# A change to a kernel

A Trainium2 kernel in Tile. Each change is traced through the code before it is run; then its result is given, and at the end why.

## The inputs

From the reference program:

~~~python
D_MODEL = 1024
BATCH = 1
SEQ = 256
DEPTH = 2
GRID_W = 64
HEAD_DIM = 64
ROPE_THETA = 10000.0
NEG_INF = -1e30
LN_EPS = 1e-5
A_HEADS = 8
A_KV_HEADS = 2
A_WINDOW = 128
A_BLOCK = 128
B_HEADS = 8
B_KH = 8
B_KW = 16
B_QW = 16
C_HEADS = 4
C_VDIM = 2 * HEAD_DIM
C_BLOCK = 128
D_WIDTH = 512
D_BLOCKS = 8
D_CONV = 4
LRU_C = 8.0
N_BRANCH = 4
BRANCH_W = 512
PEER_HEADS = 8
PEER_KEYS = 128
PEER_N = PEER_KEYS * PEER_KEYS
PEER_QDIM = 256
PEER_TOPK = 16
PEER_CHUNK = 128
ALPHA = (2.0 * DEPTH) ** 0.25
BETA = (8.0 * DEPTH) ** -0.25
A_Q = A_HEADS * HEAD_DIM
A_KV = A_KV_HEADS * HEAD_DIM
B_QKV = B_HEADS * HEAD_DIM
C_QK = C_HEADS * 2 * HEAD_DIM
C_V = C_HEADS * C_VDIM
GATE_COLS = N_BRANCH * D_MODEL
IN_SPLITS = (A_Q, A_KV, A_KV, B_QKV, B_QKV, B_QKV, C_QK, C_QK, C_V, D_WIDTH, D_WIDTH, GATE_COLS)
IN_COLS = A_Q + 2 * A_KV + 3 * B_QKV + 2 * C_QK + C_V + 2 * D_WIDTH + GATE_COLS
kernel_name = 'hybrid_gated_encoder'
~~~

The reference program's inputs, by name, type and shape:

~~~text
x: float32 [1, 256, 1024]
c: float32 [1, 1024]
w_ada: float32 [2, 1024, 6144]
b_ada: float32 [2, 6144]
w_in: float32 [2, 1024, 8960]
b_gate: float32 [2, 4096]
a_sink: float32 [2, 8]
b_rpb: float32 [2, 8, 15, 31]
c_lambda: float32 [2, 4, 64]
c_norm_g: float32 [2, 512]
d_conv_w: float32 [2, 4, 512]
d_conv_b: float32 [2, 512]
d_wa: float32 [2, 2, 8, 64, 64]
d_ba: float32 [2, 2, 512]
d_wx: float32 [2, 2, 8, 64, 64]
d_bx: float32 [2, 2, 512]
d_lam: float32 [2, 2, 512]
w_branch: float32 [2, 4, 512, 1024]
w_out: float32 [2, 1024, 1024]
ln_g: float32 [2, 2, 1024]
ln_b: float32 [2, 2, 1024]
p_wq: float32 [2, 1024, 2048]
p_subkeys: float32 [2, 8, 2, 128, 128]
p_u: float32 [2, 16384, 1024]
p_v: float32 [2, 16384, 1024]
~~~

## The kernel

This version passes the check below. Parts that the changes do not touch are left out, as marked.

~~~python
import math
from collections import deque
from contextlib import ExitStack
import numpy as np
import concourse.bass as bass
import concourse.tile as tile
from concourse import mybir
F32 = mybir.dt.float32
F32R = mybir.dt.float32r
BF = mybir.dt.bfloat16
I32 = mybir.dt.int32
U32 = mybir.dt.uint32
AF = mybir.ActivationFunctionType
OP = mybir.AluOpType
AX = mybir.AxisListType.X
DEPTH, T, D = 2, 256, 1024
NC8 = 8
ALPHA = (2.0 * DEPTH) ** 0.25
EPS = 1e-5
NEG = -1e30
P_BADA, P_BG, P_LNG, P_LNB = 0, 96, 160, 192
P_NG, P_CW, P_CB, P_BA, P_BX, P_LAM = 224, 232, 264, 272, 288, 304
NPRM = 320
C_ID, C_PERM, C_IOTA, C_COS, C_SIN, C_MA, C_MB = 0, 128, 256, 384, 640, 896, 1152
NCST = 1216
AQ, AK, AV, BQ, BK, BV, CQ, CK, CV, DX, DG, GATE = 0, 4, 5, 6, 10, 14, 18, 22, 26, 30, 34, 38
class Background:
    def __init__(self, width):
        self.active, self.pending = [None] * width, deque()
    def add(self, make):
        self.pending.append(make)
    def step(self, lane):
        if self.active[lane] is None:
            if not self.pending:
                return None
            self.active[lane] = self.pending.popleft()(lane)
        try:
            return next(self.active[lane])
        except StopIteration:
            self.active[lane] = None
            return 0.0
    def round(self):
        return any([self.step(i) is not None for i in range(len(self.active))])
    def run(self, budget):
        while budget > 0:
            c = self.step(0)
            if c is None:
                return 0.0
            budget -= c
        return -budget
class Job:
    def __init__(self, src=None, mm=None, post=None, func=None, ada=None, pre=None):
        self.src, self.mm, self.post, self.func, self.ada, self.pre = src, mm, post, func, ada, pre
        self.ready = False
def hybrid_encoder(tc, A, stop=None, dump=None):
    nc = tc.nc
    es = ExitStack()
    with es:
        es.enter_context(tc.manual_schedule())
        pp = es.enter_context(tc.tile_pool(name="persist", bufs=1))
        big = es.enter_context(tc.tile_pool(name="big", bufs=1))
        hp = es.enter_context(tc.tile_pool(name="hp", bufs=1))
        st = es.enter_context(tc.tile_pool(name="stream", bufs=2))
        wk = es.enter_context(tc.tile_pool(name="work", bufs=2))
        dr = es.enter_context(tc.tile_pool(name="dram", bufs=1, space=bass.MemoryType.DRAM))
        ps = es.enter_context(tc.tile_pool(name="psum", bufs=1, space=bass.MemoryType.PSUM))
        _body(tc, nc, A, pp, big, hp, st, wk, ps, dr, stop, dump)
def _body(tc, nc, A, pp, big, hp, st, wk, ps, dr, stop, dump):
    V, S, PE = nc.vector, nc.scalar, nc.tensor
    def bank(k, shape, dt=F32, name="bk"):
        return ps.tile(shape, dt, name=f"{name}{k}", tag=f"k{k}")
    prm = pp.tile([128, NPRM], F32, name="prm")
    nc.sync.dma_start(prm, A["prm"])
    xd = dr.tile([128, NC8, T], F32, name="xd")
    mods = [pp.tile([128, 48], F32, name=f"mods{l}") for l in range(DEPTH)]
    sink = pp.tile([128, 16], F32, name="sink")
    lam = pp.tile([128, DEPTH], F32, name="lamv")
    cst = pp.tile([128, 896], F32, name="cst")
    ident, perm, iota = (cst[:, o:o + 128] for o in (C_ID, C_PERM, C_IOTA))
    cos, sin = cst[:, C_COS:C_COS + T], cst[:, C_SIN:C_SIN + T]
    mska = pp.tile([128, 2, 128], BF, name="mska")
    mskb = pp.tile([128, 64], BF, name="mskb")
    idbf = pp.tile([128, 128], BF, name="idbf")
    ones = pp.tile([128, 1], F32, name="ones")
    sp2 = pp.tile([128, 16], F32, name="sp2")
    spn = pp.tile([128, 16], F32, name="spn")
    hba = pp.tile([128, 32], F32, name="hba")
    hbg = pp.tile([128, 64], F32, name="hbg")
    fold = pp.tile([128, 2, 2, NC8], F32, name="fold")
    opsc = pp.tile([128, NC8], F32, name="opsc")
    state = {}
    def make_cact():
        cact = wk.tile([128, D], F32, name="cact", tag="cx", bufs=1)
        nc.sync.dma_start(cact, bass.AP(tensor=A["c"].tensor, offset=A["c"].offset, ap=[[0, 128], [1, D]]))
        for k in range(4):
            x = cact[:, k * T:(k + 1) * T]
            th = wk.tile([128, T], F32, name="silu", tag="t1k", bufs=5)
            S.activation(th, x, AF.Tanh, scale=0.5)
            V.scalar_tensor_tensor(x, th, 1.0, x, op0=OP.add, op1=OP.mult)
            V.tensor_scalar(x, x, 0.5, None, op0=OP.mult)
        state["cact"] = cact
    make_cact()
    def late_setup():
        nc.sync.dma_start(cst, A["cst"][:, :896])
        tmp = big.tile([128, 320], F32, name="masks", tag="gA")
        nc.sync.dma_start(tmp, A["cst"][:, 896:])
        for t, n in ((sink, "a_sink"),):
            nc.sync.dma_start(t, bass.AP(tensor=A[n].tensor, offset=A[n].offset, ap=[[0, 128], [1, 16]]))
        V.tensor_copy(mska, tmp[:, :256].rearrange("p (a b) -> p a b", a=2))
        V.tensor_copy(mskb, tmp[:, 256:])
# ... lines 111 to 114 left out
        lt = big.tile([128, DEPTH, 2, 2, 64], F32, name="lamt", tag="gB0")
        nc.sync.dma_start(lt.rearrange("p l a b d -> p (l a b d)"),
                          bass.AP(tensor=A["c_lambda"].tensor, offset=A["c_lambda"].offset, ap=[[0, 128], [1, DEPTH * 256]]))
        d2 = big.tile([128, DEPTH * 2, 64], F32, name="lamd", tag="gB1")
        V.tensor_tensor(d2, lt.rearrange("p l a b d -> p (l a) b d")[:, :, 0], lt.rearrange("p l a b d -> p (l a) b d")[:, :, 1], op=OP.mult)
        s4 = wk.tile([128, DEPTH, 2], F32, name="lams", tag="tiny")
        V.tensor_reduce(s4.rearrange("p l a -> p (l a)"), d2, AX, OP.add)
        e4 = wk.tile([128, DEPTH, 2], F32, name="lame", tag="tiny")
        S.activation(e4, s4, AF.Exp)
        for l in range(DEPTH):
            V.tensor_tensor(lam[:, l:l + 1], e4[:, l, 0:1], e4[:, l, 1:2], op=OP.subtract)
            V.tensor_scalar(lam[:, l:l + 1], lam[:, l:l + 1], 0.8 - 0.6 * math.exp(-0.3 * l), None, op0=OP.add)
        lm = prm[:, P_LAM:P_LAM + 16]
        w = wk.tile([128, 6, 16], F32, name="sp", tag="tiny")
# ... lines 129 to 144 left out
    def drain():
        while any([b.round() for b in bgs.values()]):
            pass
    def drained(b):
        while b.round():
            pass
    def split_hi(hi, src, scale=1.0):
        S.activation(hi, src, AF.Copy, scale=scale)
    def split_lo(lo, src, hi):
        V.tensor_tensor(lo, src, hi.bitcast(F32), op=OP.subtract)
    def prod(out, whi, wlo, xhi, xlo, n, start=True, stop=True):
        for c in range(n):
            PE.matmul(out, whi(c), xhi(c), start=start and c == 0, stop=False)
            PE.matmul(out, whi(c), xlo(c), start=False, stop=False)
            PE.matmul(out, wlo(c), xhi(c), start=False, stop=stop and c == n - 1)
    def ada_job(l, n):
        def f(raw):
            V.tensor_tensor_reduce(out=raw, in0=raw, in1=state["cact"], scale=1.0,
                                   scalar=prm[:, P_BADA + 48 * l + n:P_BADA + 48 * l + n + 1],
                                   op0=OP.mult, op1=OP.add, accum_out=mods[l][:, n:n + 1])
        return Job(src=A["w_ada"][l, n], ada=f)
    def new_h():
        hi = hp.tile([128, NC8, T], F32R, name="hhi")
        lo = hp.tile([128, NC8, T], F32R, name="hlo")
        return hi, lo
    def stats(r, stp, first, last):
        sq = wk.tile([128, T], F32, name="sq", tag="t1k", bufs=5)
        S.activation(sq, r, AF.Square)
        for i, a in enumerate((r, sq)):
            for t in range(2):
                PE.matmul(stp[:, 2 * i + t:2 * i + t + 1], a[:, t * 128:(t + 1) * 128], ones,
                          start=first and i == 0 and t == 0, stop=last and i == 1 and t == 1, skip_group_check=True)
    def rsqrt(y, v, n):
        w = wk.tile([128, 3, n], F32, name="newton", tag="newton")
        V.tensor_scalar(w[:, 0].bitcast(I32), v.bitcast(I32), -0.5, float(0x5f3759df), op0=OP.mult, op1=OP.add)
        V.tensor_scalar(w[:, 1], v, 0.5, None, op0=OP.mult)
        for k in range(4):
            V.tensor_tensor(w[:, 2], w[:, 0], w[:, 0], op=OP.mult)
            V.tensor_tensor(w[:, 2], w[:, 2], w[:, 1], op=OP.mult)
            V.scalar_tensor_tensor(w[:, 0] if k < 3 else y, w[:, 2], 1.5, w[:, 0], op0=OP.subtract, op1=OP.mult)
    def bcast_col(out, col):
        PE.transpose(out, col.to_broadcast([128, 128]), ident)
    def norm(stp, r, emit):
        w = wk.tile([128, 4, 2], F32, name="lnw", tag="lnw")
        V.tensor_scalar(w[:, 0], stp[:, 0:2], 1.0 / D, None, op0=OP.mult)
        V.tensor_tensor(w[:, 1], w[:, 0], w[:, 0], op=OP.mult)
        V.scalar_tensor_tensor(w[:, 2], stp[:, 2:4], 1.0 / D, w[:, 1], op0=OP.mult, op1=OP.subtract)
        V.tensor_scalar(w[:, 2], w[:, 2], 0.0, EPS, op0=OP.max, op1=OP.add)
        rs = wk.tile([128, 2, 2], F32, name="rs", tag="rs")
        rsqrt(rs[:, 0], w[:, 2], 2)
        V.scalar_tensor_tensor(rs[:, 1], w[:, 0], -1.0, rs[:, 0], op0=OP.mult, op1=OP.mult)
        b = bank(6, [128, 2, T], name="lnb")
        for i in range(2):
            for t in range(2):
                bcast_col(b[:, i, t * 128:(t + 1) * 128], rs[:, i, t:t + 1])
        for m in range(NC8):
            t1 = wk.tile([128, T], F32, name="lnt", tag="t1k", bufs=5)
            V.tensor_tensor(t1, r[:, m], b[:, 0], op=OP.mult)
            V.tensor_tensor(t1, t1, b[:, 1], op=OP.add)
            emit(m, t1)
    def norm_to_h(stp, r, hi, lo, sc, sh, g, b):
        V.tensor_scalar(fold[:, 1, 0], g, ALPHA, None, op0=OP.mult)
        V.tensor_scalar(fold[:, 1, 1], b, ALPHA, None, op0=OP.mult)
        V.tensor_scalar(opsc, sc, 1.0, None, op0=OP.add)
# ... lines 209 to 211 left out
        def emit(m, t2):
            h = wk.tile([128, T], F32, name="hf", tag="t1k", bufs=5)
            S.activation(h, t2, AF.Identity, scale=fold[:, 0, 0, m:m + 1], bias=fold[:, 0, 1, m:m + 1])
            split_hi(hi[:, m], h)
            split_lo(lo[:, m], h, hi[:, m])
            S.activation(t2, t2, AF.Identity, scale=fold[:, 1, 0, m:m + 1], bias=fold[:, 1, 1, m:m + 1])
            S.dma_start(xd[:, m], t2)
        norm(stp, r, emit)
    jobs = []
    def start_chunk(m):
        if m == 0:
            state["h"] = new_h()
        hi, lo = state["h"]
        x = state["x"][:, m]
        V.tensor_scalar(opsc[:, m:m + 1], mods[0][:, 8 + m:9 + m], 1.0, None, op0=OP.add)
        h = wk.tile([128, T], F32, name="hf", tag="t1k", bufs=5)
        S.activation(h, x, AF.Identity, scale=opsc[:, m:m + 1], bias=mods[0][:, m:m + 1])
        split_hi(hi[:, m], h)
        split_lo(lo[:, m], h, hi[:, m])
    def start_x():
        x = big.tile([128, NC8, T], F32, name="x0", tag="gB1")
        nc.sync.dma_start(x, A["x"])
        state["x"] = x
    def start_end():
        x = state["x"]
        S.activation(x, x, AF.Copy, scale=ALPHA)
        S.dma_start(xd, x)
    def layer(l):
        pv = lambda o, w=1: prm[:, o:o + w]
        def mix_begin():
            m = big.tile([128, 64, T], F32, name="mixA", tag="gA")
            state["m"] = m
            state["bh"] = big.tile([128, 2, 16, T], F32R, name="mixB", tag="gB0")
            state["gt"] = big.tile([128, 32, T], F32, name="mixG", tag="gB1")
            state["sb"] = 0
            mf = m.rearrange("p a b -> p (a b)")
            state["wblk"] = mf[:, 55 * 256:63 * 256].rearrange("p (k j) -> p k j", k=16)
            nc.sync.dma_start(state["wblk"], A["d_w"][l])
            state["dxp"] = mf[:, 34 * 256:34 * 256 + 4 * 260].rearrange("p (c t) -> p c t", c=4)
            V.memset(state["dxp"][:, :, 0:2], 0.0)
            V.memset(state["dxp"][:, :, 258:259], 0.0)
        def sbank(shape, name):
            state["sb"] ^= 1
            return bank(3 + state["sb"], shape, name=name)
        def w_in_job(n, post):
            def mm(hi, lo):
                out = bank(state["pk"], [128, T], name="main")
                state["pk"] ^= 1
                state["out"] = out
                xh, xl = state["h"]
                prod(out, lambda c: hi[:, c], lambda c: lo[:, c], lambda c: xh[:, c], lambda c: xl[:, c], NC8)
                return out
            return Job(src=A["w_in"][l, n], mm=mm, post=post)
        def rope_post(n, slot, scale):
            def post(out):
                raw = wk.tile([128, T], F32, name="ropex", tag="t1k", bufs=5)
                S.activation(raw, out, AF.Copy, scale=scale)
                def gen(lane):
                    yield 0.0
                    rot = bank(2, [128, T], name="rot")
                    PE.matmul(rot, perm, raw, start=True, stop=True)
                    dst = state["m"][:, slot]
                    V.tensor_tensor(dst, raw, cos, op=OP.mult)
                    t2 = wk.tile([128, T], F32, name="ropet", tag="t1k", bufs=5)
                    V.tensor_tensor(t2, rot, sin, op=OP.mult)
                    V.tensor_tensor(dst, dst, t2, op=OP.add)
                bgs["small"].add(gen)
            return post
        def copy_post(slot, scale=1.0):
            def post(out):
                S.activation(state["m"][:, slot], out, AF.Copy, scale=scale)
            return post
        def v_post(dst):
            def post(out):
                raw = wk.tile([128, T], F32, name="vx", tag="t1k", bufs=5)
                S.activation(raw, out, AF.Copy)
                def gen(lane):
                    yield 0.0
                    p = bank(2, [128, 2, 128], name="vt")
                    for t in range(2):
                        PE.transpose(p[:, t], raw[:, t * 128:(t + 1) * 128], ident)
                    V.tensor_copy(dst(), p)
                bgs["small"].add(gen)
            return post
        def vdst(slot, n, k):
            def f():
                v = state["m"][:, slot:slot + n].rearrange("p a b -> p (a b)").rearrange("p (t e) -> p t e", t=2)
                return v[:, :, k * 128:(k + 1) * 128]
            return f
        def vtok(slot, n):
            return state["m"][:, slot:slot + n].rearrange("p a b -> p (a b)").rearrange("p (t e) -> p t e", t=2)
        def bsplit(src, k, scale=1.0):
            bh = state["bh"]
            split_hi(bh[:, 0, k], src)
            split_lo(bh[:, 1, k], src, bh[:, 0, k])
        def to_keys(e):
            pt = bank(5, [128, 2, T], name="pt")
            for t in range(2):
                for kc in range(2):
                    PE.transpose(pt[:, kc, t * 128:(t + 1) * 128], e[:, t, kc * 128:(kc + 1) * 128], ident)
            pts = wk.tile([128, 2, T], F32, name="pts", tag="pts", bufs=2)
            S.activation(pts, pt, AF.Copy)
            return pts
        def values(o, vsl, pts):
            for kc in range(2):
                PE.matmul(o, vsl(kc), pts[:, kc], start=kc == 0, stop=kc == 1)
        def scores(s, q, k, pb, mask):
            for t in range(2):
                PE.matmul(s[:, t], q[pb:pb + 64, t * 128:(t + 1) * 128], k[pb:pb + 64], start=True, stop=mask is None)
                if mask is not None:
                    mask(s, t)
        def mask_a(s, t):
            PE.matmul(s[:, t, 128 * (1 - t):128 * (2 - t)], idbf, mska[:, t], start=False, stop=True)
        def mask_b(s, t):
            PE.matmul(s[:, t].rearrange("p (a b) -> p a b", a=4), idbf, mskb[:, None, :].to_broadcast([128, 4, 64]), start=False, stop=True)
        def pair(lane, branch, c):
# ... lines 328 to 330 left out
            for g in range(2):
# ... lines 332 to 344 left out
                w = wk.tile([128, 5, 2], F32, name="aw", tag=f"aw{lane}", bufs=2)
                e = wk.tile([128, 2, T], F32, name="e", tag=f"e{lane}", bufs=1)
# ... lines 347 to 371 left out
        def load_bias():
            b = state["m"][:, 39:55].rearrange("p a b -> p (a b)").rearrange("p (t h k) -> p t h k", h=8, t=2)
            state["bias"] = b
            for t in range(2):
                nc.sync.dma_start(b[:, t].rearrange("p h k -> p (h k)"), A["rpb"][l, t])
        def head_c(lane, c):
            m = state["m"]
            e = []
            w = wk.tile([128, 2, 5, 2], F32, name="cw", tag="cw", bufs=2)
            for g in range(2):
# ... lines 382 to 385 left out
                e.append(wk.tile([128, 2, T], F32, name="e", tag=f"e{g}", bufs=1))
# ... lines 387 to 396 left out
            def tail(lane):
                yield 0.0
                o = bank(6 + c % 2, [128, T], name="oc")
                values(o, lambda kc: vtok(26, 4)[:, kc, 128 * c:128 * c + 128], pts)
                od = m[:, 13 + c]
                S.activation(od, o, AF.Copy)
                sq = wk.tile([128, T], F32, name="sqc", tag="t1k", bufs=5)
# ... lines 404 to 408 left out
                ms = wk.tile([128, 2, 2], F32, name="msc", tag="cms", bufs=2)
# ... lines 410 to 415 left out
                ng = wk.tile([128, 1], F32, name="ngc", tag="cng", bufs=2)
# ... lines 417 to 420 left out
        def lru(lane):
# ... lines 422 to 425 left out
            for c in range(4):
                cw = lambda k: pv(P_CW + 16 * l + 4 * k + c)
                V.tensor_scalar(xc[:, c], dxp[:, c, 0:T], cw(0), pv(P_CB + 4 * l + c), op0=OP.mult, op1=OP.add)
                for k in range(1, 4):
# ... lines 430 to 432 left out
            for d in range(2):
                for c in range(4):
# ... lines 435 to 437 left out
                    col = 8 * l + 4 * d + c
                    S.activation(tr[:, c], z[:, 0], AF.Tanh, scale=0.5, bias=hba[:, col:col + 1])
                    S.activation(ti[:, c], z[:, 1], AF.Tanh, scale=0.5, bias=hba[:, 16 + col:16 + col + 1])
                    S.activation(aa[:, c], tr[:, c], AF.Exp, scale=spn[:, col:col + 1], bias=spn[:, col:col + 1])
                    S.activation(tr[:, c], tr[:, c], AF.Tanh, scale=sp2[:, col:col + 1], bias=sp2[:, col:col + 1])
                    V.scalar_tensor_tensor(ti[:, c], ti[:, c], 1.0, xc[:, c], op0=OP.add, op1=OP.mult)
                    yield 1.4
                S.activation(tr, tr, AF.Sqrt)
                yield 1.3
                for c in range(4):
                    V.scalar_tensor_tensor(tr[:, c], aa[:, c], 1.0, tr[:, c], op0=OP.add, op1=OP.mult)
                    V.scalar_tensor_tensor(tr[:, c], tr[:, c], 0.5, ti[:, c], op0=OP.mult, op1=OP.mult)
                    dst = hf[:, c] if d == 0 else ti[:, c]
                    f = (lambda a: a) if d == 0 else (lambda a: a[:, ::-1])
                    V.tensor_tensor_scan(f(dst), f(aa[:, c]), f(tr[:, c]), 0.0, OP.mult, OP.add)
                    if d == 1:
                        V.tensor_tensor(hf[:, c], hf[:, c], ti[:, c], op=OP.add)
                    yield 1.5
            dg = m[:, 30:34]
            S.activation(dg, dg, AF.Gelu_apprx_tanh)
            yield 1.0
            for c in range(4):
                V.tensor_tensor(hf[:, c], hf[:, c], dg[:, c], op=OP.mult)
                bsplit(hf[:, c], 12 + c)
                yield 1.0
        jobs.append(Job(func=mix_begin))
        for c in range(4):
            def dxpost(out, c=c):
                S.activation(state["dxp"][:, c, 2:2 + T], out, AF.Copy)
            jobs.append(w_in_job(DX + c, dxpost))
        for c in range(4):
            jobs.append(w_in_job(DG + c, copy_post(30 + c)))
        jobs.append(Job(func=lambda: bgs["lru"].add(lru)))
        for c in range(4):
            jobs.append(w_in_job(AQ + c, rope_post(AQ + c, c, 0.125)))
        jobs.append(w_in_job(AK, rope_post(AK, 4, 1.0)))
        jobs.append(w_in_job(AV, v_post(vdst(21, 1, 0))))
        def a_ready():
            for c in range(4):
                bgs["attn"].add(lambda lane, c=c: pair(lane, 0, c))
        for c in range(4):
            jobs.append(w_in_job(BQ + c, copy_post(5 + c, 0.125)))
            if c == 1:
                jobs.append(Job(func=a_ready))
        for c in range(4):
            jobs.append(w_in_job(BK + c, copy_post(9 + c)))
        for c in range(4):
            jobs.append(w_in_job(BV + c, v_post(vdst(22, 4, c))))
        for c in range(4):
            jobs.append(w_in_job(CQ + c, rope_post(CQ + c, 13 + c, 0.125)))
            if c == 1:
                def b_ready():
                    drained(bgs["lru"])
                    load_bias()
                    for c in range(4):
                        bgs["attn"].add(lambda lane, c=c: pair(lane, 1, c))
                jobs.append(Job(func=b_ready))
        for c in range(4):
            jobs.append(w_in_job(CK + c, rope_post(CK + c, 17 + c, 1.0)))
        for c in range(4):
            jobs.append(w_in_job(CV + c, v_post(vdst(26, 4, c))))
        def gate_post(k):
            def post(out):
                S.activation(state["gt"][:, k], out, AF.Tanh, scale=0.5, bias=hbg[:, 32 * l + k:32 * l + k + 1])
            return post
        for k in range(32):
            jobs.append(w_in_job(GATE + k, gate_post(k)))
            if k == 3:
                def c_ready():
                    drained(bgs["attn"])
                    def heads(lane):
                        for c in range(4):
                            yield from head_c(lane, c)
                            yield 0.0
                    bgs["attn"].add(heads)
                jobs.append(Job(func=c_ready))
        def merge_begin():
            drain()
            state["mx"] = new_h()
            state["acc"] = None
            state["r"] = state["m"][:, 5:13]
            nc.sync.dma_start(state["r"], xd)
        jobs.append(Job(func=merge_begin))
        def branch_job(m, half):
            def mm(hi, lo):
                out = bank(state["pk"], [128, 2, T], name="main")
                state["pk"] ^= 1
                bh = state["bh"]
                for b in range(2):
                    o = 4 * (2 * half + b)
                    prod(out[:, b], lambda c: hi[:, 4 * b + c], lambda c: lo[:, 4 * b + c],
                         lambda c: bh[:, 0, o + c], lambda c: bh[:, 1, o + c], 4)
                return out
            def post(out):
                gt = state["gt"]
                t = [wk.tile([128, T], F32, name="gm", tag="t1k", bufs=5) for _ in range(2)]
                for b in range(2):
                    V.scalar_tensor_tensor(t[b], gt[:, 8 * (2 * half + b) + m], 1.0, out[:, b], op0=OP.add, op1=OP.mult)
                if half == 0:
                    acc = wk.tile([128, T], F32, name="gacc", tag="t1k", bufs=5)
                    V.tensor_tensor(acc, t[0], t[1], op=OP.add)
                    state["acc"] = acc
                else:
                    acc = state["acc"]
                    V.tensor_tensor(acc, acc, t[0], op=OP.add)
                    V.tensor_tensor(acc, acc, t[1], op=OP.add)
                    xh, xl = state["mx"]
                    split_hi(xh[:, m], acc, scale=0.5)
                    V.scalar_tensor_tensor(xl[:, m], acc, 0.5, xh[:, m].bitcast(F32), op0=OP.mult, op1=OP.subtract)
            return Job(src=A["w_br"][l, m, half], mm=mm, post=post)
        for m in range(NC8):
            for half in range(2):
                jobs.append(branch_job(m, half))
        def out_begin():
            state["st"] = bank(7, [128, 4], name="lnst")
        def out_job(m):
            def mm(hi, lo):
                out = bank(state["pk"], [128, T], name="main")
                state["pk"] ^= 1
                xh, xl = state["mx"]
                prod(out, lambda c: hi[:, c], lambda c: lo[:, c], lambda c: xh[:, c], lambda c: xl[:, c], NC8)
                return out
            def post(out):
                r = state["r"][:, m]
                V.scalar_tensor_tensor(r, out, mods[l][:, 16 + m:17 + m], r, op0=OP.mult, op1=OP.add)
                stats(r, state["st"], m == 0, m == NC8 - 1)
            return Job(src=A["w_out"][l, m], mm=mm, post=post)
        jobs.append(Job(func=out_begin))
        for m in range(NC8):
            jobs.append(out_job(m))
        def ln1():
            state["h"] = new_h()
            hi, lo = state["h"]
            norm_to_h(state["st"], state["r"], hi, lo, mods[l][:, 32:40], mods[l][:, 24:32],
                      pv(P_LNG + 16 * l, 8), pv(P_LNB + 16 * l, 8))
        jobs.append(Job(func=ln1))
        def peer_begin():
            state["GA"] = big.tile([128, 64, T], F32, name="GA", tag="gA")
            sk = big.tile([128, 16, 128], F32, name="subk", tag="gB0")
            nc.sync.dma_start(sk, A["subk"][l])
            state["sk"] = sk
            tk = big.tile([128, 8192], F32, name="topk", tag="gB1")
            o = 0
            def take(shape, dt=F32):
                nonlocal o
                n = int(np.prod(shape))
                a = tk[:, o:o + n]
                o += n
                if dt != F32:
                    a = a.bitcast(dt)
                if len(shape) == 2:
                    return a.rearrange("p (a b) -> p a b", a=shape[0])
                if len(shape) == 3:
                    return a.rearrange("p (a b c) -> p a b c", a=shape[0], b=shape[1])
                return a
# ... lines 593 to 600 left out
            ijg = wk.tile([128, 3, T], F32, name="ijg", tag="cx", bufs=1)
# ... lines 602 to 606 left out
        jobs.append(Job(func=peer_begin))
        def top16(sets):
            for val, vals, idx, rep in sets:
                V.max(vals[:, 0:8], val)
            for val, vals, idx, rep in sets:
                V.match_replace(rep, vals[:, 0:8], val, -3e38)
            for val, vals, idx, rep in sets:
                V.max(vals[:, 8:16], rep)
            for val, vals, idx, rep in sets:
                V.max_index(idx[:, 0:8], vals[:, 0:8], val)
            for val, vals, idx, rep in sets:
                V.max_index(idx[:, 8:16], vals[:, 8:16], rep)
        def scores_gen(k, q):
            def gen(lane):
                tk = state["tk"]
                yield 0.0
                sp = bank(2, [128, 2, 128], name="ssc")
                for t in range(2):
                    PE.matmul(sp[:, t], q[:, t * 128:(t + 1) * 128], state["sk"][:, k], start=True, stop=True)
                s = tk["s"][k]
                S.activation(s, sp, AF.Copy)
                def top(lane):
                    top16([(s[:, t], tk["sv"][t][:, k], tk["si"][t][:, k], tk["rep"][t]) for t in range(2)])
                    yield 2.05
                bgs["topk"].add(top)
            return gen
        def select_gen(t):
# ... lines 634 to 646 left out
            sm = wk.tile([128, 2, 8], F32, name="gsum", tag="tiny")
# ... lines 648 to 676 left out
        def slots(lo, hi):
            out = []
            for a, b, key in ((0, 64, "GA"), (64, 96, "GB0"), (96, 128, "GB1")):
                x, y = max(a, lo), min(b, hi)
                if x < y:
                    out.append(state[key][:, x - a:y - a])
            return out
        def weights_gen():
            NB = 4
            def onehots(t0):
                a = wk.tile([128, NB, 128], F32, name="oha", tag=f"e{t0 // NB % 2}", bufs=1)
                b = wk.tile([128, NB, 128], F32, name="ohb", tag="pts", bufs=2)
                for k in range(NB):
                    t = t0 + k
                    V.tensor_scalar(a[:, k], iota, state["iT"][:, t:t + 1], state["gT"][:, t:t + 1], op0=OP.is_equal, op1=OP.mult)
                    V.tensor_scalar(b[:, k], iota, state["jT"][:, t:t + 1], None, op0=OP.is_equal)
                return a, b
            state["GB0"] = big.tile([128, 32, T], F32, name="GB0", tag="gB0")
            state["GB1"] = big.tile([128, 32, T], F32, name="GB1", tag="gB1")
# ... lines 696 to 718 left out
        def topk_all(lane):
            for t in range(2):
                yield from select_gen(t)
            yield from weights_gen()
        def wq_job(k):
            def mm(hi, lo):
                out = bank(state["pk"], [128, T], name="main")
                state["pk"] ^= 1
                xh, xl = state["h"]
                prod(out, lambda c: hi[:, c], lambda c: lo[:, c], lambda c: xh[:, c], lambda c: xl[:, c], NC8)
                return out
            def post(out):
                q = wk.tile([128, T], F32, name="qf", tag="t1k", bufs=5)
                S.activation(q, out, AF.Copy)
                bgs["small"].add(scores_gen(k, q))
                if k == 15:
                    drained(bgs["small"])
                    bgs["topk"].add(topk_all)
            return Job(src=A["p_wq"][l, k], mm=mm, post=post)
        for k in range(16):
            jobs.append(wq_job(k))
        def u_job(j):
            def mm(hi, lo):
                out = bank(state["pk"], [128, T], name="main")
                state["pk"] ^= 1
                xh, xl = state["h"]
                prod(out, lambda c: hi[:, c], lambda c: lo[:, c], lambda c: xh[:, c], lambda c: xl[:, c], NC8)
                return out
            def post(out):
                while j >= 64 and state["GB0"] is None:
                    bgs["topk"].step(0)
                dst = slots(j, j + 1)[0][:, 0]
                n = state["tok"]
                if n:
                    t = wk.tile([128, T], F32, name="gel", tag="t1k", bufs=5)
                    S.activation(t[:, :n], out[:, :n], AF.Gelu_apprx_tanh)
                    if n < T:
                        S.activation(dst[:, n:], out[:, n:], AF.Gelu_apprx_tanh)
                    V.tensor_tensor(dst[:, :n], dst[:, :n], t[:, :n], op=OP.mult)
                else:
                    S.activation(dst, out, AF.Gelu_apprx_tanh)
                state["jc"] = j + 1
            return Job(src=A["p_u"][l, j], mm=mm, post=post)
        for j in range(128):
            jobs.append(u_job(j))
        def v_begin():
            drain()
            if l + 1 < DEPTH:
                make_cact()
            state["acc4"] = [bank(k, [128, 2, T], name="vacc") for k in range(4)]
            state["pk"] = 0
        jobs.append(Job(func=v_begin))
        def v_job(j):
            def pre():
                src = slots(j, j + 1)[0][:, 0]
                w2 = wk.tile([128, 2, T], F32R, name="wv", tag=f"e{j % 2}", bufs=1)
                split_hi(w2[:, 0], src)
                split_lo(w2[:, 1], src, w2[:, 0])
                state["wv", j] = w2
            def mm(hi, lo):
                w2 = state.pop(("wv", j))
                wh, wl = w2[:, 0], w2[:, 1]
                for m in range(NC8):
                    o = state["acc4"][m // 2][:, m % 2]
                    s0 = j == 0 and m % 2 == 0
                    PE.matmul(o, hi[:, m], wh, start=s0, stop=False, skip_group_check=True)
                    PE.matmul(o, hi[:, m], wl, start=False, stop=False, skip_group_check=True)
                    PE.matmul(o, lo[:, m], wh, start=False, stop=j == 127, skip_group_check=True)
                return None
            return Job(src=A["p_v"][l, j], mm=mm, pre=pre)
        def load_r():
            r = big.tile([128, NC8, T], F32, name="r2", tag="gA")
            nc.sync.dma_start(r, xd)
            state["r"] = r
        for j in range(128):
            jobs.append(v_job(j))
            if l + 1 < DEPTH and j % 2 == 1 and j // 2 < 48:
                jobs.append(ada_job(l + 1, j // 2))
            if j == 110:
                jobs.append(Job(func=load_r))
        def ln2():
            stp = bank(7, [128, 4], name="lnst")
            r = state["r"]
            for m in range(NC8):
                V.scalar_tensor_tensor(r[:, m], state["acc4"][m // 2][:, m % 2], mods[l][:, 40 + m:41 + m], r[:, m],
                                       op0=OP.mult, op1=OP.add)
                stats(r[:, m], stp, m == 0, m == NC8 - 1)
            g, b = pv(P_LNG + 16 * l + 8, 8), pv(P_LNB + 16 * l + 8, 8)
            if l + 1 < DEPTH:
                state["h"] = new_h()
                hi, lo = state["h"]
                norm_to_h(stp, r, hi, lo, mods[l + 1][:, 8:16], mods[l + 1][:, 0:8], g, b)
            else:
                def emit(m, t2):
                    o = wk.tile([128, T], F32, name="of", tag="t1k", bufs=5)
                    S.activation(o, t2, AF.Identity, scale=g[:, m:m + 1], bias=b[:, m:m + 1])
                    nc.sync.dma_start(A["out"][:, m], o)
                norm(stp, r, emit)
        jobs.append(Job(func=ln2))
    state["pk"] = 0
    jobs.append(Job(func=start_x))
    for m in range(NC8):
        jobs.append(ada_job(0, 8 + m))
        jobs.append(ada_job(0, m))
        jobs.append(Job(func=lambda m=m: start_chunk(m)))
    jobs.append(Job(func=start_end))
    jobs.append(Job(func=late_setup))
    a = len(jobs)
    for l in range(DEPTH):
        layer(l)
    rest = [16 + m for m in range(8)] + [24 + m for m in range(24)]
    out, k = jobs[:a], 0
    for i, j in enumerate(jobs[a:]):
        out.append(j)
        if j.src is not None and j.mm is not None and k < len(rest) and i % 2 == 1:
            out.append(ada_job(0, rest[k]))
            k += 1
    jobs = out
    if stop is not None:
        jobs = jobs[:stop(jobs)]
    if dump is not None:
        state["dump"] = dump
    srcs = [j for j in jobs if j.src is not None]
    nload = nsplit = 0
    NRAW, LOOK = 3, 2
    raws, splits = {}, {}
    def load(n):
        nonlocal nload
        while nload < min(n, len(srcs)):
            r = st.tile([128, NC8, 128], F32, name="raw", tag="raw", bufs=NRAW)
            nc.sync.dma_start(r.rearrange("p a b -> p (a b)"), srcs[nload].src)
            raws[nload] = r
            nload += 1
    def split_his(n):
        nonlocal nsplit
        lows = []
        while nsplit < min(n, len(srcs)):
            j = srcs[nsplit]
            load(nsplit + 1)
            r = raws.pop(nsplit)
            if j.ada:
                lows.append(lambda f=j.ada, r=r: f(r.rearrange("p a b -> p (a b)")))
            else:
                hi = st.tile([128, NC8, 128], F32R, name="whi", tag="whi", bufs=LOOK + 1)
                lo = st.tile([128, NC8, 128], F32R, name="wlo", tag="wlo", bufs=LOOK + 1)
                split_hi(hi, r)
                lows.append(lambda hi=hi, lo=lo, r=r: split_lo(lo, r, hi))
                splits[nsplit] = (hi, lo)
            nsplit += 1
        return lows
    def split_los(lows):
        for f in lows:
            f()
        load(nsplit + NRAW)
    over = 0.0
    k = 0
    last = None
    for i, j in enumerate(jobs):
        if j.func is not None:
            if last is not None:
                last()
                last = None
            j.func()
            continue
        if j.ada is not None:
            split_los(split_his(k + 1 + (LOOK if k > 16 else 0)))
            k += 1
            continue
        lows = split_his(k + 1 + LOOK)
        if j.pre is not None and not j.ready:
            j.pre()
        hi, lo = splits.pop(k)
        nxt = next(x for x in jobs[i + 1:] if x.ada is None)
        drained(bgs["small"])
        if last is not None:
            last()
            last = None
        if nxt.pre is not None:
            nxt.pre()
            nxt.ready = True
        for name in ("lru", "attn", "tail"):
            bgs[name].round()
        over = bgs["topk"].run(1.6 - over)
        split_los(lows)
        out = j.mm(hi, lo)
        if j.post is not None:
            last = lambda p=j.post, o=out: p(o)
        k += 1
    if last is not None:
        last()
    if dump is not None:
        dump(state)
def _consts():
    ident = np.eye(128, dtype=np.float32)
    perm = np.zeros((128, 128), np.float32)
    for m in range(128):
        perm[m + 32 if m % 64 < 32 else m - 32, m] = 1.0
    iota = np.broadcast_to(np.arange(128, dtype=np.float32), (128, 128))
    inv = (1.0 / (np.float32(10000.0) ** (np.arange(0, 64, 2, dtype=np.float32) / np.float32(64)))).astype(np.float32)
    ang = np.arange(T, dtype=np.float32)[:, None] * inv[None, :]
    p = np.arange(128)
    cos = np.cos(ang).astype(np.float32)[:, p % 32].T
    sin = np.sin(ang).astype(np.float32)[:, p % 32].T * np.where(p % 64 < 32, -1.0, 1.0).astype(np.float32)[:, None]
    q, k = np.arange(128)[:, None], np.arange(128)[None, :]
    ma = np.concatenate([np.where(k <= q, 0.0, NEG), np.where(k >= q, 0.0, NEG)], axis=1).astype(np.float32)
    qc, kc = q % 64, np.arange(64)[None, :]
    c0 = np.clip(qc - 8, 0, 48)
    mb = np.where((kc >= c0) & (kc < c0 + 16), 0.0, NEG).astype(np.float32)
    return np.ascontiguousarray(np.concatenate([ident, perm, iota, cos, sin, ma, mb], axis=1).astype(np.float32))
def _cols(a, n):
    return a.reshape(-1, n, 128).transpose(2, 0, 1).reshape(128, -1)
def _blocks(w):
    L, K, N = w.shape
    return np.ascontiguousarray(w.reshape(L, K // 128, 128, N // 128, 128).transpose(0, 3, 2, 1, 4)).reshape(L, N // 128, 128, K)
def layout(i):
    i = {k: np.asarray(v) for k, v in i.items()}
    heads = [c + 4 * g for c in range(4) for g in range(2)]
    o = {}
    o["x"] = np.ascontiguousarray(i["x"][0].T.reshape(8, 128, T).transpose(1, 0, 2))
    o["c"] = np.ascontiguousarray(i["c"])
    o["prm"] = np.ascontiguousarray(np.concatenate([
        _cols(i["b_ada"], 48), _cols(i["b_gate"], 32), _cols(i["ln_g"], 8), _cols(i["ln_b"], 8),
        _cols(i["c_norm_g"], 4), _cols(i["d_conv_w"], 4), _cols(i["d_conv_b"], 4),
        _cols(i["d_ba"], 4), _cols(i["d_bx"], 4), _cols(i["d_lam"], 4)], axis=1))
    o["cst"] = _consts()
    o["a_sink"] = np.ascontiguousarray(i["a_sink"])
    o["c_lambda"] = np.ascontiguousarray(i["c_lambda"])
    o["w_ada"] = np.ascontiguousarray(i["w_ada"].transpose(0, 2, 1)).reshape(DEPTH, 48, 128, D)
    w = i["w_in"]
    wa = w[:, :, :512].reshape(DEPTH, D, 8, 64)[:, :, heads].reshape(DEPTH, D, 512)
    o["w_in"] = _blocks(np.concatenate([wa, w[:, :, 512:]], axis=2))
    z = np.zeros((DEPTH, 128, 2, 2, 4, 128), np.float32)
    for k, n in enumerate(("d_wa", "d_wx")):
        b = i[n].reshape(DEPTH, 2, 4, 2, 64, 64)
        for s in range(2):
            z[:, s * 64:(s + 1) * 64, k, :, :, s * 64:(s + 1) * 64] = b[:, :, :, s].transpose(0, 3, 1, 2, 4)
    o["d_w"] = z.reshape(DEPTH, 128, 16, 128)
    r = np.pad(i["b_rpb"], ((0, 0), (0, 0), (0, 0), (48, 48)))
    r = np.stack([r[:, :, 7 - q:11 - q] for q in range(4)], axis=1)
    r = np.stack([r[..., 63 - q:127 - q] for q in range(64)], axis=2)
    o["rpb"] = np.ascontiguousarray(r).reshape(DEPTH, 2, 128, 8 * T)
    b = i["w_branch"]
    ba = b[:, :1].reshape(DEPTH, 1, 8, 64, D)[:, :, heads].reshape(DEPTH, 1, 512, D)
    b = np.concatenate([ba, b[:, 1:]], axis=1)
    b = b.reshape(DEPTH, 2, 8, 128, 8, 128).transpose(0, 4, 1, 3, 2, 5)
    o["w_br"] = np.ascontiguousarray(b).reshape(DEPTH, 8, 2, 128, D)
    o["w_out"] = _blocks(i["w_out"])
    o["p_wq"] = _blocks(i["p_wq"])
    o["subk"] = np.ascontiguousarray(i["p_subkeys"].reshape(DEPTH, 16, 128, 128).transpose(0, 3, 1, 2))
    o["p_u"] = np.ascontiguousarray(i["p_u"].reshape(DEPTH, 128, 128, 8, 128).transpose(0, 2, 4, 3, 1)).reshape(DEPTH, 128, 128, D)
    o["p_v"] = np.ascontiguousarray(i["p_v"].reshape(DEPTH, 128, 128, D).transpose(0, 2, 1, 3))
    return o
def kernel(**inputs):
    import concourse.bacc as bacc
    from concourse.bass_utils import run_bass_kernel_spmd
    arrays = layout(inputs)
    nc = bacc.Bacc("TRN2", target_bir_lowering=False, num_devices=1)
    aps = {n: nc.dram_tensor(f"in_{n}", a.shape, mybir.dt.from_np(a.dtype), kind="ExternalInput").ap() for n, a in arrays.items()}
    aps["out"] = nc.dram_tensor("out_x", (128, NC8, T), F32, kind="ExternalOutput").ap()
    with tile.TileContext(nc) as tc:
        hybrid_encoder(tc, aps)
    r = run_bass_kernel_spmd(nc, [{f"in_{n}": a for n, a in arrays.items()}], core_ids=[0])
    y = r.results[0]["out_x"]
    return np.ascontiguousarray(y.transpose(1, 0, 2).reshape(D, T).T).reshape(1, T, D)
~~~

## The check

Each version is built for the chip and then run in the instruction-level simulator with its race detector on. The run must end, and the outputs must be finite and agree with the reference within bounds. A version can fail by a data race, a semaphore race, a deadlock, NaN or inf, wrong values, a read of memory that it has not written, or a refusal by the build. The simulator fills memory that was never written with NaN and refuses most reads of bytes that still belong to an earlier tile. Tile gives a tile its slot at its first write; tiles of one tag take their slots in the order in which the code first writes them, while other ready work may be reordered; a deadlock over slots is found when the kernel is built. The race detector takes semaphore waits and drains, with what follows from them, as order. Queue order serves between TensorE's matmuls and transposes, except in the row-tile case below; on another engine it does not order a compute instruction's write after an earlier compute instruction's read, whatever the distance. It also counts as data races, when nothing orders them, two engines on one PSUM bank and 32-partition quadrant, reads included; two matmuls from different row tiles of one tiling mode into one bank and quadrant; and two Pool instructions in which different Q7 cores both read or both write the same 16 partitions, the cores being counted from each operand's start partition. A wait on an engine's compute instruction covers its earlier compute instructions. Most reads of SBUF or PSUM bytes last written under another tensor's name are refused, padding included.

## Change 1, to the kernel above

~~~diff
--- before.py
+++ after.py
@@ -24,6 +24,7 @@
 C_ID, C_PERM, C_IOTA, C_COS, C_SIN, C_MA, C_MB = 0, 128, 256, 384, 640, 896, 1152
 NCST = 1216
 AQ, AK, AV, BQ, BK, BV, CQ, CK, CV, DX, DG, GATE = 0, 4, 5, 6, 10, 14, 18, 22, 26, 30, 34, 38
+ADA = [n for m in range(8) for n in (8 + m, m)] + list(range(16, 48))
 class Background:
     def __init__(self, width):
         self.active, self.pending = [None] * width, deque()
@@ -49,9 +50,9 @@
             budget -= c
         return -budget
 class Job:
-    def __init__(self, src=None, mm=None, post=None, func=None, ada=None, pre=None):
-        self.src, self.mm, self.post, self.func, self.ada, self.pre = src, mm, post, func, ada, pre
-        self.ready = False
+    def __init__(self, src=None, mm=None, post=None, func=None, pre=None):
+        self.src, self.mm, self.post, self.func, self.pre = src, mm, post, func, pre
+        self.ready, self.hooks = False, []
 def hybrid_encoder(tc, A, stop=None, dump=None):
     nc = tc.nc
     es = ExitStack()
@@ -157,15 +158,17 @@
             PE.matmul(out, whi(c), xhi(c), start=start and c == 0, stop=False)
             PE.matmul(out, whi(c), xlo(c), start=False, stop=False)
             PE.matmul(out, wlo(c), xhi(c), start=False, stop=stop and c == n - 1)
-    def ada_job(l, n):
-        def f(raw):
-            V.tensor_tensor_reduce(out=raw, in0=raw, in1=state["cact"], scale=1.0,
+    def ada_load(l, i, buf):
+        nc.sync.dma_start(buf.rearrange("p a b -> p (a b)"), A["w_ada"][l, i])
+    def ada_sum(l, i, buf):
+        for k in range(2):
+            n = ADA[2 * i + k]
+            V.tensor_tensor_reduce(out=buf[:, k], in0=buf[:, k], in1=state["cact"], scale=1.0,
                                    scalar=prm[:, P_BADA + 48 * l + n:P_BADA + 48 * l + n + 1],
                                    op0=OP.mult, op1=OP.add, accum_out=mods[l][:, n:n + 1])
-        return Job(src=A["w_ada"][l, n], ada=f)
     def new_h():
-        hi = hp.tile([128, NC8, T], F32R, name="hhi")
-        lo = hp.tile([128, NC8, T], F32R, name="hlo")
+        hi = hp.tile([128, NC8, T], F32R, name="hhi", tag="hhi")
+        lo = hp.tile([128, NC8, T], F32R, name="hlo", tag="hlo")
         return hi, lo
     def stats(r, stp, first, last):
         sq = wk.tile([128, T], F32, name="sq", tag="t1k", bufs=5)
@@ -219,6 +222,7 @@
         norm(stp, r, emit)
     jobs = []
     def start_chunk(m):
+        ada_sum(0, m, state["ada"][:, m])
         if m == 0:
             state["h"] = new_h()
         hi, lo = state["h"]
@@ -229,9 +233,12 @@
         split_hi(hi[:, m], h)
         split_lo(lo[:, m], h, hi[:, m])
     def start_x():
-        x = big.tile([128, NC8, T], F32, name="x0", tag="gB1")
+        x = big.tile([128, NC8, T], F32, name="x0", tag="gB0")
         nc.sync.dma_start(x, A["x"])
         state["x"] = x
+        state["ada"] = big.tile([128, 8, 2, D], F32, name="ada0", tag="gA")
+        for m in range(NC8):
+            ada_load(0, m, state["ada"][:, m])
     def start_end():
         x = state["x"]
         S.activation(x, x, AF.Copy, scale=ALPHA)
@@ -242,7 +249,6 @@
             m = big.tile([128, 64, T], F32, name="mixA", tag="gA")
             state["m"] = m
             state["bh"] = big.tile([128, 2, 16, T], F32R, name="mixB", tag="gB0")
-            state["gt"] = big.tile([128, 32, T], F32, name="mixG", tag="gB1")
             state["sb"] = 0
             mf = m.rearrange("p a b -> p (a b)")
             state["wblk"] = mf[:, 55 * 256:63 * 256].rearrange("p (k j) -> p k j", k=16)
@@ -461,6 +467,7 @@
                 bsplit(hf[:, c], 12 + c)
                 yield 1.0
         jobs.append(Job(func=mix_begin))
+        first = len(jobs)
         for c in range(4):
             def dxpost(out, c=c):
                 S.activation(state["dxp"][:, c, 2:2 + T], out, AF.Copy)
@@ -500,6 +507,18 @@
             def post(out):
                 S.activation(state["gt"][:, k], out, AF.Tanh, scale=0.5, bias=hbg[:, 32 * l + k:32 * l + k + 1])
             return post
+        if l == 0:
+            def stage(i):
+                if i == 0:
+                    state["ada"] = big.tile([128, 4, 2, D], F32, name="ada1", tag="gB1")
+                ada_load(0, 8 + i, state["ada"][:, i % 4])
+            w = [j for j in jobs[first:] if j.src is not None]
+            for i in range(12):
+                w[3 * i].hooks.append(lambda i=i: stage(i))
+                w[3 * i + 2].hooks.append(lambda i=i: ada_sum(0, 8 + i, state["ada"][:, i % 4]))
+        def gates_begin():
+            state["gt"] = big.tile([128, 32, T], F32, name="mixG", tag="gB1")
+        jobs.append(Job(func=gates_begin))
         for k in range(32):
             jobs.append(w_in_job(GATE + k, gate_post(k)))
             if k == 3:
@@ -790,10 +809,18 @@
             r = big.tile([128, NC8, T], F32, name="r2", tag="gA")
             nc.sync.dma_start(r, xd)
             state["r"] = r
+        todo = [(0, 20 + i) for i in range(4)] + [(1, i) for i in range(24)] if l == 0 else []
         for j in range(128):
             jobs.append(v_job(j))
-            if l + 1 < DEPTH and j % 2 == 1 and j // 2 < 48:
-                jobs.append(ada_job(l + 1, j // 2))
+            i, k = divmod(j, 4)
+            if i < len(todo):
+                if k == 0:
+                    def stage(i):
+                        state["ada", i % 2] = hp.tile([128, 2, D], F32, name="adav", tag=("hhi", "hlo")[i % 2])
+                        ada_load(*todo[i], state["ada", i % 2])
+                    jobs[-1].hooks.append(lambda i=i: stage(i))
+                elif k == 3:
+                    jobs[-1].hooks.append(lambda i=i: ada_sum(*todo[i], state["ada", i % 2]))
             if j == 110:
                 jobs.append(Job(func=load_r))
         def ln2():
@@ -818,22 +845,11 @@
     state["pk"] = 0
     jobs.append(Job(func=start_x))
     for m in range(NC8):
-        jobs.append(ada_job(0, 8 + m))
-        jobs.append(ada_job(0, m))
         jobs.append(Job(func=lambda m=m: start_chunk(m)))
     jobs.append(Job(func=start_end))
     jobs.append(Job(func=late_setup))
-    a = len(jobs)
     for l in range(DEPTH):
         layer(l)
-    rest = [16 + m for m in range(8)] + [24 + m for m in range(24)]
-    out, k = jobs[:a], 0
-    for i, j in enumerate(jobs[a:]):
-        out.append(j)
-        if j.src is not None and j.mm is not None and k < len(rest) and i % 2 == 1:
-            out.append(ada_job(0, rest[k]))
-            k += 1
-    jobs = out
     if stop is not None:
         jobs = jobs[:stop(jobs)]
     if dump is not None:
@@ -856,14 +872,11 @@
             j = srcs[nsplit]
             load(nsplit + 1)
             r = raws.pop(nsplit)
-            if j.ada:
-                lows.append(lambda f=j.ada, r=r: f(r.rearrange("p a b -> p (a b)")))
-            else:
-                hi = st.tile([128, NC8, 128], F32R, name="whi", tag="whi", bufs=LOOK + 1)
-                lo = st.tile([128, NC8, 128], F32R, name="wlo", tag="wlo", bufs=LOOK + 1)
-                split_hi(hi, r)
-                lows.append(lambda hi=hi, lo=lo, r=r: split_lo(lo, r, hi))
-                splits[nsplit] = (hi, lo)
+            hi = st.tile([128, NC8, 128], F32R, name="whi", tag="whi", bufs=LOOK + 1)
+            lo = st.tile([128, NC8, 128], F32R, name="wlo", tag="wlo", bufs=LOOK + 1)
+            split_hi(hi, r)
+            lows.append(lambda hi=hi, lo=lo, r=r: split_lo(lo, r, hi))
+            splits[nsplit] = (hi, lo)
             nsplit += 1
         return lows
     def split_los(lows):
@@ -880,15 +893,11 @@
                 last = None
             j.func()
             continue
-        if j.ada is not None:
-            split_los(split_his(k + 1 + (LOOK if k > 16 else 0)))
-            k += 1
-            continue
         lows = split_his(k + 1 + LOOK)
         if j.pre is not None and not j.ready:
             j.pre()
         hi, lo = splits.pop(k)
-        nxt = next(x for x in jobs[i + 1:] if x.ada is None)
+        nxt = jobs[i + 1]
         drained(bgs["small"])
         if last is not None:
             last()
@@ -896,6 +905,8 @@
         if nxt.pre is not None:
             nxt.pre()
             nxt.ready = True
+        for f in j.hooks:
+            f()
         for name in ("lru", "attn", "tail"):
             bgs[name].round()
         over = bgs["topk"].run(1.6 - over)
@@ -943,7 +954,8 @@
     o["cst"] = _consts()
     o["a_sink"] = np.ascontiguousarray(i["a_sink"])
     o["c_lambda"] = np.ascontiguousarray(i["c_lambda"])
-    o["w_ada"] = np.ascontiguousarray(i["w_ada"].transpose(0, 2, 1)).reshape(DEPTH, 48, 128, D)
+    a = i["w_ada"].transpose(0, 2, 1).reshape(DEPTH, 48, 128, D)[:, ADA].reshape(DEPTH, 24, 2, 128, D)
+    o["w_ada"] = np.ascontiguousarray(a.transpose(0, 1, 3, 2, 4)).reshape(DEPTH, 24, 128, 2 * D)
     w = i["w_in"]
     wa = w[:, :, :512].reshape(DEPTH, D, 8, 64)[:, :, heads].reshape(DEPTH, D, 512)
     o["w_in"] = _blocks(np.concatenate([wa, w[:, :, 512:]], axis=2))
~~~

### Trace

1. The hunks in order.
   - `ADA` is new: the pairs (8+m, m) for m = 0..7, then 16..47, 48 entries in all.
   - `Job` loses `ada` and gains `hooks`.
   - `ada_job` becomes `ada_load(l, i, buf)`, one sync DMA of [128, 2D], and `ada_sum`, two vector reductions into `mods[l]`.
   - `new_h` gets the explicit tags hhi and hlo.
   - `start_chunk` calls `ada_sum`.
   - `start_x` moves x0 to gB0, puts ada0 on gA and issues 8 loads.
   - `mix_begin` no longer makes mixG.
   - Layer 0 gets a `stage` function and hooks on the w_in jobs; every layer gets `gates_begin`.
   - The v phase gets `todo`, another `stage` and hooks, with adav tiles on hhi/hlo.
   - The job list loses its interleaving with `rest`.
   - The main loop drops the ada paths, sets `nxt = jobs[i + 1]` and runs `j.hooks`.
   - `layout` repacks `w_ada`.

2. Layout and index coverage. `[:, ADA].reshape(DEPTH, 24, 2, 128, D)` transposed to (l, 24, 128, 2, D) gives 2D values per partition, so `A["w_ada"][l, i]` is [128, 2048]. That matches `buf.rearrange("p a b -> p (a b)")` on [128, 2, 1024]. `ada_sum` uses `n = ADA[2 * i + k]`: i = 0 gives 8 and 0, i = 7 gives 15 and 7, i = 8 gives 16 and 17, i = 23 gives 46 and 47. The pairing agrees with the host side.

3. Timing of the mods, as intended. `start_chunk(m)` needs 8+m and m, and its own `ada_sum(0, m, ...)` produces them. i = 8..19 covers columns 16..39, used by `out_job` and `ln1`. i = 20..23 covers 40..47, used by `ln2`. The intended schedule is complete.

4. Sizes. ada0 is 8·2·1024·4 = 65536 bytes, equal to mixA's 64·256·4. ada1 is 4·2·1024·4 = 32768 bytes, equal to mixG's 32·256·4. adav is 2·1024·4 = 8192 bytes, equal to hhi's 8·256·4. No pool grows.

5. Start tags. First writes go x0 on gB0, ada0 on gA, then in `late_setup` masks on gA, lamt on gB0 and lamd on gB1, then mixA and mixB. x0 is last read by `S.dma_start(xd, x)` in `start_end`, before lamt. If ada0's last access were `ada_sum(0, 7, ...)` in `start_chunk(7)`, masks would follow it cleanly. That condition is tested in step 10.

6. Hook positions. The list `w` holds the src jobs between `first` and the gates: DX 4, DG 4, AQ 4, AK 1, AV 1, BQ 4, BK 4, BV 4, CQ 4, CK 4, CV 4, which is 38. The largest index used is 3·11+2 = 35, so it is in range. In the v phase i = 27 is staged at j = 108 and summed at j = 111, inside 128.

7. Which `stage` do the w_in hooks call? The first definition stands in `layer`'s body, under `if l == 0:`. Its hook is `lambda i=i: stage(i)`, which binds i but looks `stage` up when called. The second `def stage(i):` stands under `for j in range(128):`, also directly in `layer`'s body, with no nested function between. Both definitions therefore bind one local cell of the same call `layer(0)`. That call returns with all jobs appended before the main loop runs `for f in j.hooks: f()`. By then the cell has been rebound 28 times, last at j = 108, always to the v form. Each w_in hook thus runs
   `state["ada", i % 2] = hp.tile([128, 2, D], ... tag=("hhi", "hlo")[i % 2])` and `ada_load(*todo[i], state["ada", i % 2])`.
   The first `stage`, which creates ada1 and sets `state["ada"]` to it, is never called. `todo` has 28 entries, so i = 0..11 raises no Python error.

8. Trip i = 0, at the first DX job. The hook makes an adav tile on hhi, with `bufs=1`, and issues a sync DMA into it. The slot belongs to `hi` from `start_chunk(0)`. That tile is read as `xh` by `prod` in this very job's `j.mm`, which the code runs after the hooks, and by every later w_in job up to GATE 31. A tile is released only after all its accessors, so the adav DMA must wait for GATE 31's matmuls.

9. Can those matmuls go ahead? Their weights come from `nc.sync.dma_start(r..., srcs[nload].src)`, on the same sync queue, issued after the hook's DMA. At that moment only the first few raw tiles have been loaded, through LOOK and NRAW. Under `tc.manual_schedule()` the sync queue cannot issue later weight loads past a DMA waiting on its slot. The wait needs GATE 31, and GATE 31 needs those loads: a cycle. Should the loads be reordered past it, a second cycle has to be checked.

10. Trip i = 0, the sum, at w[2]. The hook runs `ada_sum(0, 8 + i, state["ada"][:, i % 4])`. Since ada1 was never made, `state["ada"]` is still ada0 on gA. The sum reads and writes ada0 rows after masks and mixA have asked for gA. With ada0 accessed up to w[35], its release comes after w[35]. The masks tile's first write, `nc.sync.dma_start(tmp, A["cst"][:, 896:])` in `late_setup`, must wait for that release. mixA waits for masks, and DX's post writes `state["dxp"]`, a view of mixA. On VectorE, `V.tensor_copy(mska, tmp[:, :256]...)` precedes the sum in program order and needs tmp. Under `tc.manual_schedule()` VectorE's instructions keep the order in which the code wrote them, so the sum cannot overtake the copy while the copy waits for the sum's slot release. This cycle does not depend on the sync queue.

11. Could it be a stale read instead of a deadlock? That would require ada0's slot to be given away with accessors outstanding. The release depends on all accessors, so masks is not placed while the sums remain. If it got past that, the sums would also use the wrong rows, giving wrong mods[0][16..39], but the slot cycle stands earlier.

12. Remaining places. In the v phase the cell holds the right `stage`; hhi and hlo are free after u_job 127, and `make_cact` in `v_begin` restores cact after ijg took cx. `gates_begin` makes mixG after lamd with no conflict. `nxt = jobs[i + 1]` always exists, as `ln2` ends the list, and a func job has `pre` None. The left-out lines of `late_setup` cannot undo the cycle, since the masks load and copy are printed.

13. Weighing. The rebinding of `stage` is certain on every run. It leads to two slot cycles: adav on hhi against the h tile still to be read, and masks on gA against ada0 still to be summed. Such a cycle is found when the kernel is built, before any value could come out wrong. The forecast is a deadlock; the nearest alternative is a refused read of bytes belonging to another tile.

Verdict before the run: it deadlocks (chance of passing: 3 in 100).

### Result

The version deadlocked.

~~~text
DeadlockException: Deadlock detected!
Tile masks_185 (needed by I-186, InstDMACopy from kernel.py::107) is waiting for a slot of tag 'gA' of pool 'big' (bufs=1); all of that tag's slots are held by ada0_115.
If the tiles on a line above must be live at the same time, raise bufs= for their tag or give some of them another tag.
  line 990, in kernel: with tile.TileContext(nc) as tc:
~~~

## Trying a fix

Steps 7 and 10 found this fault. masks_185, written by I-186 at line 107, waits for the one gA slot, which ada0_115 holds because the rebound `stage` never made ada1. The repair gives the two `stage` functions separate names.

~~~diff
--- before.py
+++ after.py
@@ -509,5 +509,5 @@
             return post
         if l == 0:
-            def stage(i):
+            def stage_in(i):
                 if i == 0:
                     state["ada"] = big.tile([128, 4, 2, D], F32, name="ada1", tag="gB1")
@@ -515,5 +515,5 @@
             w = [j for j in jobs[first:] if j.src is not None]
             for i in range(12):
-                w[3 * i].hooks.append(lambda i=i: stage(i))
+                w[3 * i].hooks.append(lambda i=i: stage_in(i))
                 w[3 * i + 2].hooks.append(lambda i=i: ada_sum(0, 8 + i, state["ada"][:, i % 4]))
         def gates_begin():
~~~

The w_in hooks now make ada1 on gB1 and sum from it, so ada0 ends at `start_chunk(7)` and masks can follow. No adav tile takes hhi or hlo before the v phase. ada1 ends at w[35], before mixG; its four rows recur only after their sums. Sizes stay equal. The new risk is a second fault in the staging that the build deadlock hid, but every recounted slot order closes, so a pass is likely. Chance of passing: 90 in 100.

The patched version passed the check.

The run confirms that with `stage_in` named apart the check passes, so the slot wait and anything it could have hidden are gone there; the patched version was not run on a chip. The patch cures the fault for the check and gives up no overlap and no part of the change. Binding the function in the w_in hook, as in `lambda i=i, f=stage: f(i)`, would likely serve too, so separate names are not the only repair; no run tested it.

## Why change 1 failed

The deciding rule comes from the code: a stored lambda binds its default `i=i` when it is made, but looks the helper's name up in the enclosing call's scope when it runs. Before the change these lines were protected because each `ada_job(l, n)` call returned its own `f` with its own `n`, and the sums read tiles of the stream pool, so no late sum could hold `gA`.

On a chip. The build stops while the instructions are being ordered, so no program exists and nothing reaches a chip.

The trace in hindsight. Steps 7 and 10 decided it, and both hold: the rebound `stage`, then `ada0` kept on `gA` by the later sums.

Step 9's cycle, `adav` on hhi against the later weight loads, is not named by the message, and no run tested it on its own. The patched version does not have it: its w_in hooks write `ada1`.

Step 12 cleared the v phase and `gates_begin`; the pass of the patched version agrees with that in the simulator.

To carry over. When closures stored in a job list look up a helper by name only when they run, check whether a `def` or an assignment rebinds that name between the point where the closure is stored and the point where it runs. If one does, trace which tile each deferred call really touches and whether that keeps an old slot held.
